# A change to a kernel

A Trainium2 kernel in Tile. Each change is traced through the code before it is run; then its result is given, and at the end why.

## The inputs

From the reference program:

~~~python
D_MODEL = 2048
BATCH = 1
SEQ = 1024
DEPTH = 1
D_MIX = D_MODEL
POOL_WIDTH = D_MIX // 2
SSM_WIDTH = D_MIX - POOL_WIDTH
POOL_WINDOWS = (2, 4, 8, 16)
N_POOL_GROUPS = len(POOL_WINDOWS)
POOL_GROUP = POOL_WIDTH // N_POOL_GROUPS
SSM_GROUP = 16
N_SSM_GROUPS = SSM_WIDTH // SSM_GROUP
SSM_STATE = 64
PLE_DIM = 256
EPS = 1e-6
DT_MIN = 1e-3
DT_MAX = 1e-1
A_RE_MAX = -1e-4
kernel_name = "hybrid_pool_s5_parallel_heads"
_drawn_inputs = setup_inputs
def setup_inputs(seed: int = 0) -> dict:
    key = jax.random.key(seed)
    ks = jax.random.split(key, 20)
    f32 = jnp.float32
    n = lambda k, shape, s: jax.random.normal(k, shape, f32) * s
    x = jax.random.normal(ks[0], (BATCH, SEQ, D_MODEL), f32)
    p = jax.random.normal(ks[1], (DEPTH, BATCH, SEQ, PLE_DIM), f32)
    norm_gain = 1.0 + n(ks[2], (DEPTH, D_MODEL), 0.02)
    w_in = n(ks[3], (DEPTH, D_MODEL, 2 * D_MIX), D_MODEL ** -0.5)
    w_pool = n(ks[4], (DEPTH, N_POOL_GROUPS, POOL_GROUP, POOL_GROUP), POOL_GROUP ** -0.5)
    pool_scale = 1.0 + n(ks[5], (DEPTH, POOL_WIDTH), 0.02)
    a_re = -0.5 + n(ks[6], (DEPTH, N_SSM_GROUPS, SSM_STATE), 0.01)
    a_im = (math.pi * jnp.arange(SSM_STATE, dtype=f32))[None, None, :] + n(
        ks[7], (DEPTH, N_SSM_GROUPS, SSM_STATE), 0.01)
    log_dt = jax.random.uniform(ks[8], (DEPTH, N_SSM_GROUPS), f32,
                                math.log(DT_MIN), math.log(DT_MAX))
    b_scale = (2.0 * SSM_GROUP) ** -0.5
    b_re = n(ks[9], (DEPTH, N_SSM_GROUPS, SSM_STATE, SSM_GROUP), b_scale)
    b_im = n(ks[10], (DEPTH, N_SSM_GROUPS, SSM_STATE, SSM_GROUP), b_scale)
    c_scale = SSM_STATE ** -0.5
    c_re = n(ks[11], (DEPTH, N_SSM_GROUPS, SSM_GROUP, SSM_STATE), c_scale)
    c_im = n(ks[12], (DEPTH, N_SSM_GROUPS, SSM_GROUP, SSM_STATE), c_scale)
    d_skip = n(ks[13], (DEPTH, SSM_WIDTH), 1.0)
    w_glu = n(ks[14], (DEPTH, SSM_WIDTH, 2 * SSM_WIDTH), SSM_WIDTH ** -0.5)
    w_out = n(ks[15], (DEPTH, D_MIX, D_MODEL), D_MIX ** -0.5)
    w_ple = n(ks[16], (DEPTH, PLE_DIM, D_MODEL), PLE_DIM ** -0.5)
    w_ple_gate = n(ks[17], (DEPTH, D_MODEL, D_MODEL), D_MODEL ** -0.5)
    final_gain = 1.0 + n(ks[18], (D_MODEL,), 0.02)
    return {"x": x, "p": p, "norm_gain": norm_gain, "w_in": w_in, "w_pool": w_pool,
            "pool_scale": pool_scale, "a_re": a_re, "a_im": a_im, "log_dt": log_dt,
            "b_re": b_re, "b_im": b_im, "c_re": c_re, "c_im": c_im, "d_skip": d_skip,
            "w_glu": w_glu, "w_out": w_out, "w_ple": w_ple, "w_ple_gate": w_ple_gate,
            "final_gain": final_gain}
def setup_inputs(seed=0):
    import zlib
    import numpy as np
    out = dict(_drawn_inputs(seed))
    spreads = {}
    factors = {'norm_gain': 5.666,
     'pool_scale': 22.026,
     'a_re': 64.0,
     'a_im': 41.92,
     'log_dt': 42.184,
     'b_re': 58.896,
     'b_im': 58.88,
     'c_re': 59.28,
     'c_im': 58.264,
     'final_gain': 8.054,
     'p': 7.946,
     'w_ple': 7.938,
     'w_ple_gate': 8.0}
    for name, (base, spread) in spreads.items():
        noise = np.random.default_rng([zlib.crc32(name.encode()), seed]).standard_normal(out[name].shape)
        drawn = base * np.exp(spread * noise) if base else spread * noise
        out[name] = __import__('jax').numpy.asarray(drawn.astype(out[name].dtype))
    for name, factor in factors.items():
        out[name] = (out[name] * factor).astype(out[name].dtype)
    return out
~~~

## The kernel

This version passes the check below. Parts that the changes do not touch are left out, as marked.

~~~python
from contextlib import ExitStack
import concourse.bass as bass
import concourse.tile as tile
from concourse import mybir
from concourse._compat import with_exitstack
from concourse.masks import make_identity
F32 = mybir.dt.float32
F32R = mybir.dt.float32r
I32 = mybir.dt.int32
AF = mybir.ActivationFunctionType
ALU = mybir.AluOpType
PSUM = bass.MemoryType.PSUM
DRAM = bass.MemoryType.DRAM
P = 128
L = 1024
HT = 512
D = 2048
KD = D // P
W = 1024
KW = W // P
G = 64
N = 64
C = 16
T = 8
NC = L // T
EPS = 1e-6
A_RE_MAX = -1e-4
MAGIC = 12582912.0
NAW = 4
LW = 1
S0 = 40
X0, X1, X2 = 4, 6, 12
NW = 6
@with_exitstack
def hybrid_trunk(ctx: ExitStack, tc: tile.TileContext, x, p, norm_gain, w_in, w_pool, pool_scale,
                 a_re, a_im, log_dt, b_re, b_im, c_re, c_im, d_skip, w_glu, w_out, w_ple,
                 w_ple_gate, final_gain, out):
    nc = tc.nc
    sp = nc.sync
    dve = nc.vector
    act = nc.scalar
    pool = nc.gpsimd
    pe = nc.tensor
    x = x[0]
    p = p[0, 0]
# ... lines 46 to 48 left out
    w_glu = w_glu[0].rearrange("(k p) c -> p k c", p=P)
    w_out = w_out[0].rearrange("(k p) c -> p k c", p=P)
    w_ple = w_ple[0].rearrange("(k p) c -> p k c", p=P)
    w_ple_gate = w_ple_gate[0].rearrange("(k p) c -> p k c", p=P)
    cst = ctx.enter_context(tc.tile_pool(name="cst", bufs=1))
    s_p = ctx.enter_context(tc.tile_pool(name="s_p", bufs=32))
    q_p = ctx.enter_context(tc.tile_pool(name="q_p", bufs=2))
    r_p = ctx.enter_context(tc.tile_pool(name="r_p", bufs=3))
    w_p = ctx.enter_context(tc.tile_pool(name="w_p", bufs=NW))
    st_p = ctx.enter_context(tc.tile_pool(name="st_p", bufs=11))
    mm_p = ctx.enter_context(tc.tile_pool(name="mm_p", bufs=4, space=PSUM))
    aux_p = ctx.enter_context(tc.tile_pool(name="aux_p", bufs=4, space=PSUM))
    dr = ctx.enter_context(tc.tile_pool(name="dr", bufs=1, space=DRAM))
    ctx.enter_context(tc.manual_schedule())
    xT_d = dr.tile([D, L], F32, name="xT_d")
    u_d = dr.tile([W, T, NC], F32, name="u_d")
    g_d = dr.tile([W, T, NC], F32, name="g_d")
    sg_d = dr.tile([W, L], F32, name="sg_d")
    pg_d = dr.tile([W, L], F32, name="pg_d")
    ya_d = dr.tile([W, L], F32, name="ya_d")
    h_d = dr.tile([D, L], F32, name="h_d")
    B_d = dr.tile([P, G, P], F32, name="B_d")
    L_d = dr.tile([P, G, P], F32, name="L_d")
    K_d = dr.tile([G * C * P + P], F32, name="K_d")
    def st(dt=F32, shape=(P, HT), name="st"):
        return st_p.tile(list(shape), dt, tag="st", name=name)
    def slot(name):
        return s_p.tile([P, 2, HT], F32R, tag="S", name=name)
    def aux(name="aux"):
        return aux_p.tile([P, HT], F32, tag="aux", name=name)
    def f(ap):
        return ap.bitcast(F32)
    def tt(eng, o, a, b, op):
        eng.tensor_tensor(out=o, in0=a, in1=b, op=op)
    def ts(eng, o, a, s1, op0, s2=None, op1=None):
        if op1 is None:
            eng.tensor_scalar(out=o, in0=a, scalar1=s1, scalar2=None, op0=op0)
        else:
            eng.tensor_scalar(out=o, in0=a, scalar1=s1, scalar2=s2, op0=op0, op1=op1)
    def stt(o, a, s, b, op0, op1):
        dve.scalar_tensor_tensor(out=o, in0=a, scalar=s, in1=b, op0=op0, op1=op1)
    ident = cst.tile([P, P], F32, name="ident")
    make_identity(nc, ident)
    ones = cst.tile([P, P], F32, name="ones")
    dve.memset(ones, 1.0)
    inv = cst.tile([P, 16], F32, name="inv")
    for i in range(16):
        pool.memset(inv[:, i:i + 1], 1.0 / (i + 1))
    sgn = cst.tile([P, 2], F32, name="sgn")
# ... lines 98 to 101 left out
    mhalf = cst.tile([P, 4], F32, name="mhalf")
    pool.memset(mhalf, -0.5)
    AR = cst.tile([P, 64], F32, name="AR")
    AI = cst.tile([P, 64], F32, name="AI")
    AR2 = cst.tile([P, 64], F32, name="AR2")
    AI2 = cst.tile([P, 64], F32, name="AI2")
    tA = cst.tile([P, 64], F32, name="tA")
    tB = cst.tile([P, 64], F32, name="tB")
    dT = cst.tile([64, 16], F32, name="dT")
    same = cst.tile([64, C], F32, name="same")
    parT = cst.tile([P, 24], F32, name="parT")
    mask = cst.tile([P, T], F32, name="mask")
# ... lines 114 to 117 left out
    rstd = cst.tile([P, L], F32, tag="rs", name="rstd")
    ssq = cst.tile([P, 2, 4, 9], F32, name="ssq")
    rs4 = cst.tile([P, 2, 4], F32, name="rs4")
    chunks = []
    steps = []
    def chunk(ap, nk):
        chunks.append({"ap": ap, "nk": nk, "raw": None, "last": None})
        return len(chunks) - 1
    def step(ch, kk, mats, pre=(), post=()):
        chunks[ch]["last"] = len(steps)
        steps.append({"ch": ch, "kk": kk, "mats": mats, "pre": list(pre), "post": list(post),
                      "w": None, "nw": 1, "dur": 1.28 * len(mats)})
    def wide_step(ch, mats, post=()):
        if ch is not None:
            chunks[ch]["last"] = len(steps)
        steps.append({"ch": ch, "kk": None, "mats": mats, "pre": [], "post": list(post),
                      "w": None, "nw": 0 if ch is None else 2, "dur": 0.64 * len(mats)})
    acts = {}
    banks = {}
    bg = []
    clock = [0.0, 0.0]
    late = []
    def store(o, i, n=1):
        late.append([n, o, i])
    def emit_stores(every=False):
        for e in list(late):
            e[0] -= 1
            if e[0] < 0 or every:
                late.remove(e)
                sp.dma_start(out=e[1], in_=e[2])
    def load(c):
        ch = chunks[c]
        ch["raw"] = r_p.tile([P, 4, P], F32, tag="raw", name="raw")
        o = ch["raw"][:, 0:ch["nk"]]
        if len(ch["ap"].shape) == 2:
            o = o.rearrange("p a c -> p (a c)")
        sp.dma_start(out=o, in_=ch["ap"])
    def split(s):
        sd = steps[s]
        if sd["ch"] is None:
            return
        if sd["kk"] is None:
            raw = chunks[sd["ch"]]["raw"].rearrange("p a c -> p (a c)")
            sd["w"] = split_wide(raw)
            return
        raw = chunks[sd["ch"]]["raw"][:, sd["kk"]:sd["kk"] + 2]
        w = w_p.tile([P, 2, 2, P], F32R, tag="w", name="w")
        act.copy(out=w[:, 0], in_=raw)
        tt(dve, w[:, 1], raw, f(w[:, 0]), ALU.subtract)
        sd["w"] = w
    def split_wide(raw):
        hi, lo = (w_p.tile([P, 2, 2, P], F32R, tag="w", name="w").rearrange(
            "p a b c -> p (a b c)") for _ in range(2))
        act.copy(out=hi, in_=raw)
        tt(dve, lo, raw, f(hi), ALU.subtract)
        return hi, lo
    def run_mats(s):
        sd = steps[s]
        w = sd["w"]
        if sd["kk"] is None:
            for key, new, ak, cols, wk, start, stop, *part in sd["mats"]:
                part = part[0] if part else slice(0, HT)
                if start:
                    banks[key] = new()
                hi, lo = w or acts[wk]
                a = acts[ak]
                for j, (ai, b) in enumerate(((0, hi), (0, lo), (1, hi))):
                    pe.matmul(out=banks[key][:, part], lhsT=a[:, ai, cols], rhs=b[:, part],
                              start=start and j == 0, stop=stop and j == 2)
            return
        for key, ks, start, stop in sd["mats"]:
            if start:
                banks[key] = mm_p.tile([P, HT], F32, tag="mm", name="mm")
        for i in range(2):
            for j, (wi, ai) in enumerate(((0, 0), (0, 1), (1, 0))):
                for key, ks, start, stop in sd["mats"]:
                    a = acts[ks[i]]
                    pe.matmul(out=banks[key], lhsT=w[:, wi, i], rhs=a[:, ai],
                              start=start and i == 0 and j == 0, stop=stop and i == 1 and j == 2)
    SA = 4
    state = {"split": 0, "load": 0}
    def emit_loads():
        while state["load"] < len(chunks):
            c = state["load"]
            if c >= 3 and chunks[c - 3]["last"] >= state["split"]:
                return
            load(c)
            state["load"] += 1
    def emit(s):
        emit_loads()
        emit_stores()
        while (state["split"] <= min(s + SA, len(steps) - 1)
               and sum(d["nw"] for d in steps[s:state["split"] + 1]) <= NW):
            ch = steps[state["split"]]["ch"]
            if ch is not None and ch >= state["load"]:
                emit_loads()
                if ch >= state["load"]:
                    break
            split(state["split"])
            state["split"] += 1
        sd = steps[s]
        for fn in sd["pre"]:
            fn()
        while clock[1] <= clock[0]:
# ... lines 222 to 225 left out
        run_mats(s)
        clock[0] += sd["dur"]
        for fn in sd["post"]:
            fn()
        sd["w"] = None
    def block(wap, ks, halves, akey, bkey, post):
        n = len(ks)
        for c0 in range(0, n, 4):
            nk = min(4, n - c0)
            ch = chunk(wap[:, c0:c0 + nk], nk)
            for kk in range(0, nk, 2):
                k = c0 + kk
                mats = [((bkey, h), [(akey(ks[k + i]), h) for i in range(2)], k == 0, k + 2 == n)
                        for h in halves]
                last = k + 2 == n
                step(ch, kk, mats, post=[(lambda h=h: post(h)) for h in halves] if last else ())
    xq = {}
    def x_load(h, j, half=None):
        def ld(o, c, n):
            sp.dma_start(out=o, in_=x[h * HT:(h + 1) * HT, c:c + n].rearrange(
                "(t q) c -> q t c", q=P))
        if h and j == 7:
            xq[h, j] = [st(name="xl").rearrange("p (t c) -> p t c", t=4) for _ in range(2)]
            for d in range(2):
                ld(xq[h, j][d], j * 256 + d * P, P)
            return
        if h:
            t = s_p.tile([P, 4, 256], F32, tag="S", name="xs")
        else:
            if j % 4 == 0 and not half:
                xq["t"] = q_p.tile([P, 4, 4, 256], F32, tag="Q", name="xq")
            t = xq["t"][:, j % 4]
        xq[h, j] = [t[:, :, 0:P], t[:, :, P:]]
        xq["w", h, j] = t
        if half is None:
            ld(t, j * 256, 256)
        else:
            ld(xq[h, j][half], j * 256 + half * P, P)
    def x_proc(h, j, ds=(0, 1)):
        for d in ds:
            xr = xq[h, j][d]
            k = 2 * j + d
            b = aux()
            for i in range(4):
                pe.transpose(b[:, i * P:(i + 1) * P], xr[:, i], ident)
            xt = st(name="xt")
            act.copy(out=xt, in_=b)
            sl = slot("hn")
            acts[("hn", k), h] = sl
            ts(dve, sl[:, 0], xt, parT[:, k:k + 1], ALU.mult)
            stt(sl[:, 1], xt, parT[:, k:k + 1], f(sl[:, 0]), ALU.mult, ALU.subtract)
            store(xT_d[k * P:(k + 1) * P, h * HT:(h + 1) * HT], xt, 2)
    def x_sq(h, j):
        junk = st(name="junk")
        xr = xq.pop((h, j))
        if h and j == 7:
            for i in range(4):
                for d in range(2):
                    act.activation(out=junk[:, 0:P], in_=xr[d][:, i], func=AF.Square,
                                   accum_out=ssq[:, h, i, j + d:j + d + 1])
            return
        w = xq.pop(("w", h, j))
        for i in range(4):
            act.activation(out=junk[:, 0:256], in_=w[:, i], func=AF.Square,
                           accum_out=ssq[:, h, i, j:j + 1])
    def x_rstd_a(h):
        dve.tensor_reduce(out=rs4[:, h], in_=ssq[:, h, :, 0:8 + h], axis=mybir.AxisListType.X, op=ALU.add)
        ts(dve, rs4[:, h], rs4[:, h], 1.0 / D, ALU.mult, EPS, ALU.add)
        tt(pool, rs4[:, h], rs4[:, h], mhalf, ALU.pow)
    def x_rstd_d(h):
        dg = st(name="dg")
        for i in range(4):
            ts(dve, dg[:, i * P:(i + 1) * P], ident, rs4[:, h, i:i + 1], ALU.mult)
        xq["dg", h] = dg
    def x_rstd_b(h):
        b = aux()
        dg = xq.pop(("dg", h))
        for i in range(4):
            pe.matmul(out=b[:, i * P:(i + 1) * P], lhsT=ones, rhs=dg[:, i * P:(i + 1) * P],
                      start=True, stop=True)
        act.copy(out=rstd[:, h * HT:(h + 1) * HT], in_=b)
    def rs(h):
        return rstd[:, h * HT:(h + 1) * HT]
    def u_post(mb):
        def post(h):
            o = st(name="u")
            b = banks.pop((("u", mb), h))
            tt(dve, o.rearrange("p (t k) -> p k t", t=T), b.rearrange("p (k t) -> p k t", t=T),
               rs(h).rearrange("p (k t) -> p k t", t=T), ALU.mult)
            store(u_d[mb * P:(mb + 1) * P, :, h * 64:(h + 1) * 64],
                  o.rearrange("p (t k) -> p t k", t=T))
        return post
    held = []
    def gate_post(nm, mb, dst):
        def post(h):
            b = banks.pop(((nm, mb), h))
            tt(dve, b, b, rs(h), ALU.mult)
            s = st(name="gs")
            act.activation(out=s, in_=b, func=AF.Sigmoid)
            held.append((s, b))
            if h:
                for i in range(2):
                    s, b = held.pop(0)
                    tt(dve, s, s, b, ALU.mult)
                    store(dst[mb * P:(mb + 1) * P, i * HT:(i + 1) * HT], s, 2)
        return post
    def hn_key(k):
        return ("hn", k)
    ALLK = list(range(KD))
    def in_cols(col):
        return w_in[:, :, col * P:(col + 1) * P]
    def u_raw(mb):
        o = xq["u", mb] = st(name="u")
        dve.tensor_copy(out=o.rearrange("p (t k) -> p k t", t=T),
                        in_=banks.pop((("u", mb), 0)).rearrange("p (k t) -> p k t", t=T))
    def u_scale(mb):
        o = xq.pop(("u", mb))
        ov = o.rearrange("p (t k) -> p t k", t=T)
        tt(dve, ov, ov, rs(0).rearrange("p (k t) -> p t k", t=T), ALU.mult)
        store(u_d[mb * P:(mb + 1) * P, :, 0:64], ov)
    NH = 4
# ... lines 347 to 363 left out
    for (h, j), at in first.items():
        at = max(1, at - X1)
# ... lines 366 to 371 left out
        at = first[h, 7] - 4
# ... lines 373 to 375 left out
    for mb in range(NH):
        steps[max(first[1, 0], first[0, 7] - X1 + 8) + mb]["pre"].append(lambda mb=mb: u_scale(mb))
    for mb in range(NH, KW):
        block(in_cols(16 + mb), ALLK, (0, 1), hn_key, ("u", mb), u_post(mb))
    pr = {}
    def wait(n):
        for _ in range(n):
            yield
    def both(*gens):
        gens = list(gens)
        while gens:
            gens = [g for g in gens if next(g, "end") != "end"]
            yield
    def ss_prep():
        qa = q_p.tile([P, 4096], F32, tag="Q", name="qa")
        qb = q_p.tile([P, 4096], F32, tag="Q", name="qb")
        PR = qa[:, 0:576].rearrange("p (i g) -> p i g", i=9)
        PI = qa[:, 576:1152].rearrange("p (i g) -> p i g", i=9)
# ... lines 394 to 405 left out
        sp.dma_start(out=tmp[:, 0], in_=log_dt[0].partition_broadcast(P))
        nb = qb[0:64, 0:2048].rearrange("g (q c) -> g q c", c=C)
        for r, src in enumerate((b_re, b_im)):
# ... lines 409 to 503 left out
        def bc(v):
            return v.unsqueeze(2).to_broadcast([P, G, C])
# ... lines 506 to 514 left out
    def bc4(v, g0):
        return v[:, g0:g0 + 4].unsqueeze(2).to_broadcast([P, 4, T, C])
    def pw(v, g0, i0):
        return v[:, i0:i0 + T, g0:g0 + 4].rearrange("p i g -> p g i").unsqueeze(3).to_broadcast(
            [P, 4, T, C])
# ... lines 520 to 545 left out
        sp.dma_start(out=K_d[G * C * P:].unsqueeze(0), in_=z[0:1, 0:P])
# ... lines 547 to 576 left out
        parts, bank = None, None
# ... lines 578 to 627 left out
    V = {}
    def u_rows(dst, g0):
        sp.dma_start(out=dst.rearrange("p (g k) -> p g k", g=4),
                     in_=u_d.rearrange("(g c) t k -> (c t) g k", c=C)[:, g0:g0 + 4])
    def ss_v():
        for i in range(2):
            V[i] = q_p.tile([P, 64, 64], F32, tag="Q", name="V")
        tiles = {}
        def ld(g0):
            if g0 < G:
                bt = st(name="vb")
                ut = st(name="vu")
                sp.dma_start(out=bt.rearrange("p (g m) -> p g m", g=4), in_=B_d[:, g0:g0 + 4])
                u_rows(ut, g0)
                tiles[g0] = bt, ut
# ... lines 643 to 646 left out
        for g0 in range(0, G, 4):
# ... lines 648 to 665 left out
            yield
    def cmul(eng, cur, prev, ar, ai, t1, t2):
        tt(eng, t1, prev, ar, ALU.mult)
        n = len(prev.shape)
        a, b = ("p (r c) -> p r c", 1) if n == 2 else ("p k (r c) -> p k r c", 2)
        sw = prev.rearrange(a, r=2)
        sw = sw[:, ::-1] if n == 2 else sw[:, :, ::-1]
        tt(eng, t2.rearrange(a, r=2), sw, ai.rearrange(a, r=2), ALU.mult)
        tt(eng, cur, cur, t1, ALU.add)
        tt(eng, cur, cur, t2, ALU.add)
    def bulk(eng, cur, prev):
        n = cur.shape[1]
        t1 = st(name="t1")[:, 0:n * 64].rearrange("p (k c) -> p k c", c=64)
        t2 = st(name="t2")[:, 0:n * 64].rearrange("p (k c) -> p k c", c=64)
        cmul(eng, cur, prev, AR.unsqueeze(1).to_broadcast([P, n, 64]),
             AI.unsqueeze(1).to_broadcast([P, n, 64]), t1, t2)
# ... lines 682 to 705 left out
        tiles = {}
        def ld(g0):
            if g0 >= G:
                return
            ttl, ut, lt = (st(name=nm) for nm in ("yt", "yu", "yl"))
            kr = K_d[g0 * C * P:]
            sp.dma_start(out=ttl.rearrange("p (g m) -> p g m", g=4),
                         in_=bass.AP(tensor=kr.tensor, offset=kr.offset,
                                     ap=[[C, P], [C * P, 4], [1, P]]))
            u_rows(ut, g0)
            sp.dma_start(out=lt.rearrange("p (g m) -> p g m", g=4), in_=L_d[:, g0:g0 + 4])
            tiles[g0] = [lt, ttl, ut]
        def mask_t(g0):
            if g0 >= G:
                return
            tm = st(name="ytm")
            tt(pool, tm.rearrange("p (g c i) -> p g i c", g=4, i=T),
               tiles[g0][1].rearrange("p (g i c) -> p g i c", g=4, i=T),
               mask.unsqueeze(1).unsqueeze(3).to_broadcast([P, 4, T, C]), ALU.mult)
            tiles[g0][1] = tm
# ... lines 726 to 778 left out
    def ssm():
        yield from ss_prep()
        yield from both(ss_b(), ss_l())
        yield
        yield from ss_v()
        yield from ss_scan()
        yield from ss_y()
    steps[S0]["pre"].append(lambda: bg.append(ssm()))
    for mb in range(KW):
        block(in_cols(24 + mb), ALLK, (0, 1), hn_key, ("sg", mb), gate_post("sg", mb, sg_d))
    for mb in range(KW):
        block(in_cols(8 + mb), ALLK, (0, 1), hn_key, ("pg", mb), gate_post("pg", mb, pg_d))
    pw_t = {}
    def pool_start(gi):
        pw_t["f", gi] = q_p.tile([P, 4, L], F32, tag="Q", name="pf")
    def v_post(mb):
        def post(h):
            if ("f", mb // 2) not in pw_t:
                pool_start(mb // 2)
            b = banks.pop((("pi", mb), h))
            v = pw_t["f", mb // 2][:, mb % 2, h * HT:(h + 1) * HT]
            tt(dve, v, b, rs(h), ALU.mult)
        return post
    def pool_win(gi, m):
# ... lines 803 to 805 left out
        src = v
# ... lines 807 to 825 left out
        if m == 0:
            pw_t["r", gi] = q_p.tile([P, 2, 2, L], F32R, tag="Q", name="pd")
# ... lines 828 to 835 left out
    def pg_load(mb):
        for h in range(2):
            pgt[mb, h] = st(name="pgt")
            sp.dma_start(out=pgt[mb, h], in_=pg_d[mb * P:(mb + 1) * P, h * HT:(h + 1) * HT])
    def ya_post(mb):
        def post(h):
            b = banks.pop((("pm", mb), h))
            g = pgt.pop((mb, h))
            stt(g, b, parT[:, 16 + mb:17 + mb], g, ALU.mult, ALU.mult)
            store(ya_d[mb * P:(mb + 1) * P, h * HT:(h + 1) * HT], g)
        return post
    def in_block(mb, halves=(0, 1)):
        block(in_cols(mb), ALLK, halves, hn_key, ("pi", mb), v_post(mb))
        if 1 in halves:
            steps[-1]["post"].append(lambda: bg.append(pool_win(mb // 2, mb % 2)))
    def pool_mm(gi):
        for m in range(2):
            mb = 2 * gi + m
            s0 = len(steps)
            wv = w_pool[gi].rearrange("(k q) c -> q k c", q=P)[:, :, m * P:(m + 1) * P]
            block(wv, [2 * gi, 2 * gi + 1], (0, 1), lambda k: ("pd", k), ("pm", mb), ya_post(mb))
            steps[s0 - 1]["pre"].append(lambda mb=mb: pg_load(mb))
    in_block(6)
    in_block(7)
# ... lines 860 to 867 left out
    pool_mm(0)
    i_last0 = len(steps)
    in_block(2, (1,))
    in_block(3, (1,))
    i_last1 = len(steps)
    ygt = {}
    def gT_load(ct, h):
        t = st(name="gt")
        sp.dma_start(out=t.rearrange("p (t k) -> p t k", t=T),
                     in_=g_d[ct * P:(ct + 1) * P, :, h * 64:(h + 1) * 64])
        ygt[ct, h] = t
    def gT_split(ct, h):
        t = ygt.pop((ct, h)).rearrange("p (t k) -> p t k", t=T)[:, ::-1]
        sl = slot("g")
        acts[("g", ct), h] = sl
        hi = sl[:, 0].rearrange("p (k t) -> p t k", t=T)
        lo = sl[:, 1].rearrange("p (k t) -> p t k", t=T)
        act.copy(out=hi, in_=t)
        tt(dve, lo, t, f(hi), ALU.subtract)
    def glu_post_b(j):
        def post(h):
            b = banks.pop((("gb", j), h))
            s = st(name="sb")
            act.activation(out=s, in_=b, func=AF.Sigmoid)
            tt(pool, s, s, ygt.pop(("sg", j, h)), ALU.mult)
            ygt["s", j, h] = s
        return post
    def glu_post_a(j):
        def post(h):
            a = banks.pop((("ga", j), h))
            s = ygt.pop(("s", j, h))
            tt(dve, s, a, s, ALU.mult)
            sl = slot("yb")
            acts[("yb", j), h] = sl
            act.copy(out=sl[:, 0], in_=s)
            tt(dve, sl[:, 1], s, f(sl[:, 0]), ALU.subtract)
        return post
    def sg_load(j, h):
        ygt["sg", j, h] = st(name="sgt")
        sp.dma_start(out=ygt["sg", j, h], in_=sg_d[j * P:(j + 1) * P, h * HT:(h + 1) * HT])
    GK = list(range(KW))
    def glu(j, halves):
        s0 = len(steps)
        block(w_glu[:, :, W + j * P:W + (j + 1) * P], GK, halves, lambda k: ("g", k), ("gb", j),
              glu_post_b(j))
        block(w_glu[:, :, j * P:(j + 1) * P], GK, halves, lambda k: ("g", k), ("ga", j),
              glu_post_a(j))
        for h in halves:
            steps[s0]["pre"].append(lambda h=h: sg_load(j, h))
    i_glu = len(steps)
    glu(0, (0,))
    glu(1, (0,))
    pool_mm(1)
    i_glu1 = len(steps)
    glu(0, (1,))
    glu(1, (1,))
    i_glu2 = len(steps)
    for j in range(2, KW):
        glu(j, (0, 1))
    for i in range(2 * KW):
        at = i_last0 - 8 + 3 * i // 2
        steps[at]["pre"].append(lambda i=i: gT_load(i % KW, i // KW))
        steps[max(at + 3, i_last0 + i)]["pre"].append(lambda i=i: gT_split(i % KW, i // KW))
    yat = {}
    def ya_load(ct, h):
        yat[ct, h] = st(name="yat")
        sp.dma_start(out=yat[ct, h], in_=ya_d[ct * P:(ct + 1) * P, h * HT:(h + 1) * HT])
    def ya_split(ct, h):
        t = yat.pop((ct, h))
        if h == 0:
            if ct % 4 == 0:
                yat["q", ct // 4] = q_p.tile([P, 4, 2, HT], F32R, tag="Q", name="yaq")
            sl = yat["q", ct // 4][:, ct % 4]
        else:
            sl = slot("ya")
        acts[("ya", ct), h] = sl
        act.copy(out=sl[:, 0], in_=t)
        tt(dve, sl[:, 1], t, f(sl[:, 0]), ALU.subtract)
    for ct in range(KW):
        steps[i_glu2 + 8 + 2 * ct]["pre"].append(lambda ct=ct: ya_load(ct, 0))
        steps[i_glu2 + 10 + 2 * ct]["pre"].append(lambda ct=ct: ya_split(ct, 0))
    xtl = {}
    def xt_load(mb, h):
        xtl[mb, h] = st(name="xtl")
        sp.dma_start(out=xtl[mb, h], in_=xT_d[mb * P:(mb + 1) * P, h * HT:(h + 1) * HT])
    def h_post(mb):
        def post(h):
            b = banks.pop((("h", mb), h))
            t = xtl.pop((mb, h))
            tt(dve, t, b, t, ALU.add)
            store(h_d[mb * P:(mb + 1) * P, h * HT:(h + 1) * HT], t)
        return post
    YK = [("ya", k) for k in range(KW)] + [("yb", k) for k in range(KW)]
    def o_block(mb, halves):
        block(w_out[:, :, mb * P:(mb + 1) * P], YK, halves, lambda k: k, ("h", mb), h_post(mb))
        for h in halves:
            steps[-3]["pre"].append(lambda h=h: xt_load(mb, h))
    i_c = len(steps)
    for h in range(2):
        for mb in range(3):
            o_block(mb, (h,))
    for ct in range(KW):
        steps[i_c + 2 * ct]["pre"].append(lambda ct=ct: ya_load(ct, 1))
        steps[i_c + 2 * ct + 2]["pre"].append(lambda ct=ct: ya_split(ct, 1))
    for mb in range(3, KD - 3):
        o_block(mb, (0, 1))
    i_c2 = len(steps)
    for h in range(2):
        for mb in range(KD - 3, KD):
            o_block(mb, (h,))
    i_d = len(steps)
    hl = {}
    def h_load(k, h):
        hl[k, h] = st(name="hl")
        sp.dma_start(out=hl[k, h], in_=h_d[k * P:(k + 1) * P, h * HT:(h + 1) * HT])
    def h_split(k, h):
        t = hl.pop((k, h))
        sl = slot("h")
        acts[("h", k), h] = sl
        act.copy(out=sl[:, 0], in_=t)
        tt(dve, sl[:, 1], t, f(sl[:, 0]), ALU.subtract)
    def p_load(k, h):
        hl["p", k, h] = st(name="pl")
        sp.dma_start(out=hl["p", k, h].rearrange("q (t c) -> q t c", t=4),
                     in_=p[h * HT:(h + 1) * HT, k * P:(k + 1) * P].rearrange(
                         "(t q) c -> q t c", q=P))
    def p_proc(k, h):
        t = hl.pop(("p", k, h))
        b = aux()
        for i in range(4):
            pe.transpose(b[:, i * P:(i + 1) * P], t[:, i * P:(i + 1) * P], ident)
        sl = slot("p")
        acts[("p", k), h] = sl
        act.copy(out=sl[:, 0], in_=b)
        tt(dve, sl[:, 1], b, f(sl[:, 0]), ALU.subtract)
    fin = {}
    o4 = cst.tile([P, 2, 4], F32, name="o4")
    CG = 4
    GW = D // CG
    def fg_load():
        t = cst.tile([P, L], F32, tag="rs", name="fg")
        sp.dma_start(out=t, in_=final_gain[0:L].partition_broadcast(P))
        fin["fg"] = [t[:, 0:GW], t[:, GW:]] + [st(name="fg") for _ in range(2)]
        for i in range(2):
            sp.dma_start(out=fin["fg"][2 + i],
                         in_=final_gain[L + i * GW:L + (i + 1) * GW].partition_broadcast(P))
    def nat(h, tb):
        return fin["nat", h][tb // 2][:, tb % 2]
    def hs_pre(k, h):
        hs = st(name="hs")
        a = acts[("h", k), h]
        tt(pool, hs, f(a[:, 0]), f(a[:, 1]), ALU.add)
        fin["hs", k, h] = hs
    def back(k, h):
        if k == 0:
            fin["nat", h] = [q_p.tile([P, 2, D], F32, tag="Q", name="nat") for _ in range(2)]
        hs = fin.pop(("hs", k, h))
        if k % 4 == 0:
            fin["b"] = [aux("bk") for _ in range(4)]
        for tb in range(4):
            pe.transpose(fin["b"][tb][:, (k % 4) * P:(k % 4 + 1) * P],
                         hs[:, tb * P:(tb + 1) * P], ident)
    def back_copy(cg, h):
        for tb in range(4):
            o = nat(h, tb)[:, cg * GW:(cg + 1) * GW]
            if tb % 2:
                dve.tensor_copy(out=o, in_=fin["b"][tb])
            else:
                act.copy(out=o, in_=fin["b"][tb])
        del fin["b"]
    def sig(cg, h, tb, part=slice(0, HT)):
        if part.start == 0:
            fin["s", tb] = st(name="sig")
        b = banks.pop(("dg", cg, h, tb, part.start))
        act.activation(out=fin["s", tb][:, part], in_=b[:, part], func=AF.Sigmoid)
    def join(cg, h, tb, part=slice(0, HT)):
        s = fin["s", tb][:, part]
        tt(dve, s, banks["dp", cg, h, tb][:, part], s, ALU.mult)
        o = nat(h, tb)[:, cg * GW + part.start:cg * GW + part.stop]
        tt(dve, o, s, o, ALU.add)
    def squares(cg, h, tb):
        o = nat(h, tb)[:, cg * GW:(cg + 1) * GW]
        act.activation(out=fin.pop(("s", tb)), in_=o, func=AF.Square,
                       accum_out=ssq[:, h, tb, cg:cg + 1])
        if not (h and cg == CG - 1):
            tt(pool, o, o, fin["fg"][cg], ALU.mult)
    def norm(h, tb):
        r = o4[:, h, tb:tb + 1]
        dve.tensor_reduce(out=r, in_=ssq[:, h, tb, 0:CG], axis=mybir.AxisListType.X, op=ALU.add)
        ts(dve, r, r, 1.0 / D, ALU.mult, EPS, ALU.add)
        tt(pool, r, r, mhalf[:, 0:1], ALU.pow)
        return r
    def final(h):
        for tb in range(4):
            r = norm(h, tb)
            for j in range(2):
                o = nat(h, tb)[:, j * 1024:(j + 1) * 1024]
                if j:
                    act.activation(out=o, in_=o, func=AF.Identity, scale=r)
                else:
                    ts(dve, o, o, r, ALU.mult)
            store(out[h * HT + tb * P:h * HT + (tb + 1) * P], nat(h, tb))
            yield
    def last(tb):
        n = nat(1, tb)
        r = norm(1, tb)
        o = n[:, 3 * GW:]
        stt(o, o, r, fin["fg"][3], ALU.mult, ALU.mult)
        act.activation(out=n[:, 0:2 * GW], in_=n[:, 0:2 * GW], func=AF.Identity, scale=r)
        o = n[:, 2 * GW:3 * GW]
        ts(dve, o, o, r, ALU.mult)
        sp.dma_start(out=out[HT + tb * P:HT + (tb + 1) * P], in_=n)
    def last_part(i):
        part = slice(i * 256, (i + 1) * 256)
# ... lines 1082 to 1092 left out
        stt(r, ssq[:, 1, 3, 4:5], 1.0 / D, r, ALU.mult, ALU.add)
        tt(pool, r, r, mhalf[:, 0:1], ALU.pow)
        for c in (2, 0, 1, 3):
            o = n[:, c * GW:(c + 1) * GW]
            if c == 2:
                ts(dve, o, o, r, ALU.mult)
            elif c == 3:
                stt(o, o, r, fin["fg"][3], ALU.mult, ALU.mult)
            else:
                act.activation(out=o, in_=o, func=AF.Identity, scale=r)
            sp.dma_start(out=out[L - P:, c * GW:(c + 1) * GW], in_=o)
    def wide(cg, h):
        return w_ple_gate[:, :, cg * GW:(cg + 1) * GW]
    def tok(tb):
        return slice(tb * P, (tb + 1) * P)
    def mm():
        return mm_p.tile([P, HT], F32, tag="mm", name="mm")
    def embed(cg, h):
        for k in range(2):
            wide_step(chunk(w_ple[:, k, cg * GW:(cg + 1) * GW], 4),
                      [(("dp", cg, h, tb), aux, (("p", k), h), tok(tb), None, k == 0, k == 1)
                       for tb in range(4)])
    for h in range(2):
        for cg in range(CG):
            s0 = len(steps)
            if h and cg == CG - 1:
                break
            for k in range(KD):
                wide_step(chunk(w_ple_gate[:, k, cg * GW:(cg + 1) * GW], 4),
                          [(("dg", cg, h, tb, 0), mm, (("h", k), h), tok(tb), None, k == 0,
                            k == KD - 1) for tb in range(4)],
                          post=[lambda tb=tb, cg=cg, h=h: sig(cg, h, tb) for tb in range(4)]
                          if k == KD - 1 else ())
            embed(cg, h)
            steps[-1]["post"].extend([lambda tb=tb, cg=cg, h=h: join(cg, h, tb)
                                      for tb in range(4)])
            at = s0 + (9 if h and cg == 0 else 2)
            for i in range(4):
                k = 4 * cg + i
                steps[at + i]["pre"].append(lambda k=k, h=h: hs_pre(k, h))
                steps[at + i + 1]["pre"].append(lambda k=k, h=h: back(k, h))
            steps[at + 5]["pre"].append(lambda cg=cg, h=h: back_copy(cg, h))
    i_e = len(steps)
    cg = CG - 1
    for tb in range(4):
        for part in ([slice(0, HT)] if tb < 3 else [slice(0, 256), slice(256, HT)]):
            for c0 in range(0, KD, 4):
                wide_step(None, [(("dg", cg, 1, tb, part.start), mm, (("h", c0 + i), 1), tok(tb),
                                  ("wl", c0 + i), c0 + i == 0, c0 + i == KD - 1, part)
                                 for i in range(4)])
            if tb == 3:
                steps[-1]["post"].append(lambda i=part.start // 256: last_part(i))
            else:
                steps[-1]["post"].append(lambda tb=tb: sig(cg, 1, tb))
                if tb:
                    steps[-1]["post"].extend([lambda tb=tb: join(cg, 1, tb),
                                              lambda tb=tb: squares(cg, 1, tb),
                                              lambda tb=tb: last(tb)])
        if tb == 0:
            embed(cg, 1)
            steps[-1]["post"].extend([lambda: join(cg, 1, 0), lambda: squares(cg, 1, 0),
                                      lambda: last(0)])
    for i in range(4):
        k = 4 * cg + i
# ... lines 1157 to 1159 left out
    for n in range(2 * CG - 1):
        for tb in range(4):
            steps[i_d + 18 * (n + 1) + tb // 2]["pre"].append(
                lambda n=n, tb=tb: squares(n % CG, n // CG, tb))
    wl = {}
    def wl_load(k):
        wl[k] = st(name="wlr")
        sp.dma_start(out=wl[k], in_=w_ple_gate[:, k, cg * GW:])
    def wl_split(k):
        raw = wl.pop(k)
        if k < 14:
            sl = slot("wl")
            hi, lo = sl[:, 0], sl[:, 1]
        elif k == 14:
            hi, lo = st(F32R, name="wlh"), st(F32R, name="wll")
        else:
            acts["wl", k] = split_wide(raw)
            return
        acts["wl", k] = hi, lo
        act.copy(out=hi, in_=raw)
        tt(dve, lo, raw, f(hi), ALU.subtract)
    i_d1 = i_d + 18 * CG
    for k in range(KD):
        at = i_d1 + 2 + 3 * k if k < 14 else i_d1 + 48 + 2 * (k - 14)
        steps[at]["pre"].append(lambda k=k: wl_load(k))
        steps[min(at + 3, i_e) if k < 15 else i_e]["pre"].append(lambda k=k: wl_split(k))
    steps[i_d + 6]["pre"].append(fg_load)
    steps[i_d1 + 2]["pre"].append(lambda: bg.append(final(0)))
    for k in range(2):
        steps[i_c2 + 4 * k]["pre"].append(lambda k=k: p_load(k, 0))
        steps[i_c2 + 4 * k + 3]["pre"].append(lambda k=k: p_proc(k, 0))
    for k in range(KD):
        at = i_c2 + 8 + k if k < 6 else i_c2 + 24 + 1 + k
        steps[at]["pre"].append(lambda k=k: h_load(k, 0))
        steps[at + 3]["pre"].append(lambda k=k: h_split(k, 0))
    for k in range(2):
        steps[i_d1 - 12 + 2 * k]["pre"].append(lambda k=k: p_load(k, 1))
        steps[i_d1 - 9 + 2 * k]["pre"].append(lambda k=k: p_proc(k, 1))
    for k in range(KD):
        at = i_d + 10 + 3 * k if k < 14 else i_d1 - 13 + (k - 14) * 2
        steps[at]["pre"].append(lambda k=k: h_load(k, 1))
        steps[at + 2]["pre"].append(lambda k=k: h_split(k, 1))
    par = st(name="par")[0:16, 0:P]
    psc = st(name="psc")[0:8, 0:P]
    dsk = st(name="dsk")[0:16, 0:64]
    x_load(0, 0, 0)
    load(0)
    sp.dma_start(out=par, in_=norm_gain[0].rearrange("(k p) -> k p", p=P))
    x_load(0, 0, 1)
    state["load"] = 1
    emit_loads()
    x_load(0, 1)
    sp.dma_start(out=dsk, in_=d_skip[0].rearrange("(k p) -> k p", p=64))
    sp.dma_start(out=psc, in_=pool_scale[0].rearrange("(k p) -> k p", p=P))
    for j in range(2, X0):
        x_load(0, j)
    b0 = aux()
    pe.transpose(b0[:, 0:16], par, ident[0:16, 0:16])
    dve.tensor_copy(out=parT[:, 0:16], in_=b0[:, 0:16])
    x_proc(0, 0, (0,))
# ... lines 1220 to 1222 left out
    def rest():
        b0 = aux()
        pe.transpose(b0[:, 0:8], psc, ident[0:8, 0:8])
        pe.transpose(b0[:, 8:16], mk, ident[0:T, 0:T])
        dve.tensor_copy(out=parT[:, 16:24], in_=b0[:, 0:8])
        dve.tensor_copy(out=mask, in_=b0[:, 8:16])
        b1 = aux()
        pe.transpose(b1[0:64, 0:16], dsk, ident[0:16, 0:16])
        dve.tensor_copy(out=dT, in_=b1[0:64, 0:16])
        dve.tensor_reduce(out=same, in_=ident[0:64, 0:64].rearrange("p (g c) -> p c g", c=C),
                          axis=mybir.AxisListType.X, op=ALU.add)
    steps[8]["pre"].append(rest)
    for s in range(len(steps)):
        emit(s)
    assert not bg, "state-space work left over"
    emit_stores(True)
_INS = ["x", "p", "norm_gain", "w_in", "w_pool", "pool_scale", "a_re", "a_im", "log_dt", "b_re",
        "b_im", "c_re", "c_im", "d_skip", "w_glu", "w_out", "w_ple", "w_ple_gate", "final_gain"]
_OUTS = [((1, 1024, 2048), "float32")]
def kernel(**inputs):
# ... lines 1243 to 1249 left out
    for name in _INS:
        a = _np.ascontiguousarray(inputs[name])
        arrays[f"in_{name}_dram"] = a
        args.append(nc.dram_tensor(f"in_{name}_dram", a.shape, _mybir.dt.from_np(a.dtype),
                                   kind="ExternalInput").ap())
    for i, (shape, dtype) in enumerate(_OUTS):
        dt = _mybir.dt.from_np(_np.dtype(dtype))
        args.append(nc.dram_tensor(f"out_{i}_dram", shape, dt, kind="ExternalOutput").ap())
# ... lines 1258 to 1263 left out
~~~

## The check

Each version is built for the chip and then run in the instruction-level simulator with its race detector on. The run must end, and the outputs must be finite and agree with the reference within bounds. A version can fail by a data race, a semaphore race, a deadlock, NaN or inf, wrong values, a read of memory that it has not written, or a refusal by the build. The simulator fills memory that was never written with NaN and refuses most reads of bytes that still belong to an earlier tile. Tile gives a tile its slot at its first write; tiles of one tag take their slots in the order in which the code first writes them, while other ready work may be reordered; a deadlock over slots is found when the kernel is built.

## Change 1, to the kernel above

~~~diff
--- before.py
+++ after.py
@@ -66,6 +66,8 @@
     sg_d = dr.tile([W, L], F32, name="sg_d")
     pg_d = dr.tile([W, L], F32, name="pg_d")
     ya_d = dr.tile([W, L], F32, name="ya_d")
+    yb_d = dr.tile([W, L], F32, name="yb_d")
+    cm_d = dr.tile([2, 4, 4 * P, HT], F32, name="cm_d")
     h_d = dr.tile([D, L], F32, name="h_d")
     B_d = dr.tile([P, G, P], F32, name="B_d")
     L_d = dr.tile([P, G, P], F32, name="L_d")
@@ -154,7 +156,15 @@
         sp.dma_start(out=o, in_=ch["ap"])
     def split(s):
         sd = steps[s]
-        if sd["ch"] is None:
+        if sd["ch"] is None and sd["kk"] is None:
+            return
+        if sd["kk"] == "s":
+            src = sd["src"]()
+            w = [w_p.tile([P, 2, 2, P], F32R, tag="w", name="w").rearrange(
+                "p a b c -> p (a b) c") for _ in range(2)]
+            act.copy(out=w[0], in_=src)
+            tt(dve, w[1], src, f(w[0]), ALU.subtract)
+            sd["w"] = w
             return
         if sd["kk"] is None:
             raw = chunks[sd["ch"]]["raw"].rearrange("p a c -> p (a c)")
@@ -174,6 +184,18 @@
     def run_mats(s):
         sd = steps[s]
         w = sd["w"]
+        if sd["kk"] == "s":
+            key, new, slab, prod, stop = sd["mats"]
+            if new:
+                banks[key] = new()
+            n = 0
+            for kp in range(4):
+                a = acts[slab, prod, kp]
+                for wi, ai in ((0, 0), (0, 1), (1, 0)):
+                    pe.matmul(out=banks[key], lhsT=w[wi][:, kp], rhs=a[:, ai],
+                              start=bool(new) and n == 0, stop=n == 11, skip_group_check=True)
+                    n += 1
+            return
         if sd["kk"] is None:
             for key, new, ak, cols, wk, start, stop, *part in sd["mats"]:
                 part = part[0] if part else slice(0, HT)
@@ -239,6 +261,78 @@
                         for h in halves]
                 last = k + 2 == n
                 step(ch, kk, mats, post=[(lambda h=h: post(h)) for h in halves] if last else ())
+    def mm():
+        return mm_p.tile([P, HT], F32, tag="mm", name="mm")
+    PRODS = ("11", "12", "s2", "s3", "s1", "s4", "22")
+    def unit_load(u, w, ks, c1, c2):
+        u["raw"] = q_p.tile([P, 2, 4, 2, 256], F32, tag="Q", name="wq")
+        for kh in range(2):
+            k0 = ks + 4 * kh
+            if c2 == c1 + 256:
+                sp.dma_start(out=u["raw"][:, kh].rearrange("p k n c -> p k (n c)"),
+                             in_=w[:, k0:k0 + 4, c1:c1 + 512])
+            else:
+                for n, c in enumerate((c1, c2)):
+                    sp.dma_start(out=u["raw"][:, kh, :, n], in_=w[:, k0:k0 + 4, c:c + 256])
+    def unit(u, name, slab, post):
+        def quad(kh, n):
+            return u["raw"][:, kh, :, n]
+        def sums(i):
+            if i == 2:
+                u["t3"] = s_p.tile([P, 4, 256], F32, tag="S", name="t3")
+                tt(dve, u["t3"], quad(1, 1), quad(0, 1), ALU.subtract)
+            elif i == 3:
+                tt(dve, quad(0, 1), quad(0, 1), quad(0, 0), ALU.subtract)
+            elif i == 4:
+                tt(dve, quad(0, 0), quad(0, 0), u["t3"], ALU.add)
+            elif i == 8:
+                tt(dve, quad(1, 0), quad(1, 0), quad(0, 0), ALU.subtract)
+        wq = {"11": lambda: quad(0, 0), "12": lambda: quad(1, 0), "s2": lambda: quad(0, 0),
+              "s3": lambda: u["t3"], "s1": lambda: quad(0, 1), "s4": lambda: quad(1, 1),
+              "22": lambda: quad(1, 0)}
+        bank = {"11": "a", "12": "f", "s2": "a", "s3": "e", "s1": "a", "s4": "a", "22": "e"}
+        new = {"11": mm, "12": mm, "s3": aux}
+        s0 = len(steps)
+        for i, prod in enumerate(PRODS):
+            for b in range(2):
+                def src(prod=prod, b=b, i=2 * i + b):
+                    sums(i)
+                    return wq[prod]()[:, :, b * P:(b + 1) * P]
+                steps.append({"ch": None, "kk": "s", "src": src, "pre": [], "w": None, "nw": 2,
+                              "mats": ((name, bank[prod], b), new.get(prod), slab, prod, None),
+                              "post": [lambda prod=prod, b=b: post(prod, b)], "dur": 2.72})
+        return s0
+    cmt = {}
+    def pair(src, i, h):
+        return src[i * P:(i + 1) * P, h * HT:(h + 1) * HT]
+    def sums_load(j, src, kp, pr_):
+        q = [s_p.tile([P, 2, HT], F32, tag="S", name="cq") for _ in range(2)]
+        cmt["q", j, kp] = q
+        for h in range(2):
+            for i in range(2):
+                sp.dma_start(out=q[h][:, i], in_=pair(src, pr_[i], h))
+    def sums_make(j, kp):
+        q = cmt.pop(("q", j, kp))
+        a11, a12, a21, a22 = q[0][:, 0], q[0][:, 1], q[1][:, 0], q[1][:, 1]
+        s1 = st(name="cs")
+        tt(dve, s1, a21, a22, ALU.add)
+        tt(dve, a21, a11, a21, ALU.subtract)
+        tt(dve, a11, s1, a11, ALU.subtract)
+        tt(dve, a12, a12, a11, ALU.subtract)
+        for i, t in enumerate((s1, a11, a21, a12)):
+            store(cm_d[j, i, kp * P:(kp + 1) * P], t, 2)
+    def comb_load(j, src, prod, kp, pr_):
+        sl = cmt[j, prod, kp] = slot("cb")
+        if prod[0] == "s":
+            i = cm_d[j, int(prod[1]) - 1, kp * P:(kp + 1) * P]
+        else:
+            i = pair(src, pr_[int(prod[1]) - 1], int(prod[0]) - 1)
+        sp.dma_start(out=f(sl[:, 1]), in_=i)
+    def comb_split(slab, j, prod, kp):
+        sl = cmt.pop((j, prod, kp))
+        acts[slab, prod, kp] = sl
+        act.copy(out=sl[:, 0], in_=f(sl[:, 1]))
+        tt(dve, sl[:, 1], f(sl[:, 1]), f(sl[:, 0]), ALU.subtract)
     xq = {}
     def x_load(h, j, half=None):
         def ld(o, c, n):
@@ -897,10 +991,7 @@
             a = banks.pop((("ga", j), h))
             s = ygt.pop(("s", j, h))
             tt(dve, s, a, s, ALU.mult)
-            sl = slot("yb")
-            acts[("yb", j), h] = sl
-            act.copy(out=sl[:, 0], in_=s)
-            tt(dve, sl[:, 1], s, f(sl[:, 0]), ALU.subtract)
+            store(pair(yb_d, j, h), s)
         return post
     def sg_load(j, h):
         ygt["sg", j, h] = st(name="sgt")
@@ -928,54 +1019,57 @@
         at = i_last0 - 8 + 3 * i // 2
         steps[at]["pre"].append(lambda i=i: gT_load(i % KW, i // KW))
         steps[max(at + 3, i_last0 + i)]["pre"].append(lambda i=i: gT_split(i % KW, i // KW))
-    yat = {}
-    def ya_load(ct, h):
-        yat[ct, h] = st(name="yat")
-        sp.dma_start(out=yat[ct, h], in_=ya_d[ct * P:(ct + 1) * P, h * HT:(h + 1) * HT])
-    def ya_split(ct, h):
-        t = yat.pop((ct, h))
-        if h == 0:
-            if ct % 4 == 0:
-                yat["q", ct // 4] = q_p.tile([P, 4, 2, HT], F32R, tag="Q", name="yaq")
-            sl = yat["q", ct // 4][:, ct % 4]
-        else:
-            sl = slot("ya")
-        acts[("ya", ct), h] = sl
-        act.copy(out=sl[:, 0], in_=t)
-        tt(dve, sl[:, 1], t, f(sl[:, 0]), ALU.subtract)
-    for ct in range(KW):
-        steps[i_glu2 + 8 + 2 * ct]["pre"].append(lambda ct=ct: ya_load(ct, 0))
-        steps[i_glu2 + 10 + 2 * ct]["pre"].append(lambda ct=ct: ya_split(ct, 0))
     xtl = {}
-    def xt_load(mb, h):
+    def xt_load(src, mb, h):
         xtl[mb, h] = st(name="xtl")
-        sp.dma_start(out=xtl[mb, h], in_=xT_d[mb * P:(mb + 1) * P, h * HT:(h + 1) * HT])
-    def h_post(mb):
-        def post(h):
-            b = banks.pop((("h", mb), h))
-            t = xtl.pop((mb, h))
-            tt(dve, t, b, t, ALU.add)
-            store(h_d[mb * P:(mb + 1) * P, h * HT:(h + 1) * HT], t)
+        sp.dma_start(out=xtl[mb, h], in_=pair(src, mb, h))
+    def o_post(n, cg):
+        def post(prod, b):
+            name = ("o", n, cg)
+            for which, c, h, last in {"11": (("a", 0, 0, 0),), "12": (("f", 0, 0, 1),),
+                                      "s2": (("a", 0, 1, 0),), "s3": (("e", 1, 1, 0),),
+                                      "s1": (("a", 1, 1, 1),), "s4": (("a", 1, 0, 1),),
+                                      "22": (("e", 0, 1, 1),)}[prod]:
+                mb = 4 * cg + 2 * c + b
+                t = xtl[mb, h]
+                tt(dve, t, banks[name, which, b], t, ALU.add)
+                if last:
+                    store(pair(h_d, mb, h), t)
+                    del xtl[mb, h]
         return post
-    YK = [("ya", k) for k in range(KW)] + [("yb", k) for k in range(KW)]
-    def o_block(mb, halves):
-        block(w_out[:, :, mb * P:(mb + 1) * P], YK, halves, lambda k: k, ("h", mb), h_post(mb))
-        for h in halves:
-            steps[-3]["pre"].append(lambda h=h: xt_load(mb, h))
-    i_c = len(steps)
-    for h in range(2):
-        for mb in range(3):
-            o_block(mb, (h,))
-    for ct in range(KW):
-        steps[i_c + 2 * ct]["pre"].append(lambda ct=ct: ya_load(ct, 1))
-        steps[i_c + 2 * ct + 2]["pre"].append(lambda ct=ct: ya_split(ct, 1))
-    for mb in range(3, KD - 3):
-        o_block(mb, (0, 1))
-    i_c2 = len(steps)
-    for h in range(2):
-        for mb in range(KD - 3, KD):
-            o_block(mb, (h,))
+    units = []
+    for n in range(2):
+        for cg in range(4):
+            u = {}
+            s0 = unit(u, ("o", n, cg), ("y", n), o_post(n, cg))
+            units.append((u, s0))
+            for at, c, h in ((0, 0, 0), (4, 0, 1), (6, 1, 1), (10, 1, 0)):
+                for b in range(2):
+                    i = max(s0 + at + b - 3, units[0][1] - 2)
+                    steps[i]["pre"].append(lambda mb=4 * cg + 2 * c + b, h=h, n=n: xt_load(
+                        h_d if n else xT_d, mb, h))
+    i_c = units[0][1]
     i_d = len(steps)
+    for i, (u, s0) in enumerate(units):
+        at = i_c - 10 if i == 0 else units[i - 1][1] + 2
+        steps[at]["pre"].append(lambda u=u, i=i: unit_load(
+            u, w_out, 8 * (i // 4), 512 * (i % 4), 512 * (i % 4) + 256))
+    prs = [[(kp, kp + 4) for kp in range(4)]] * 2
+    for j, src in ((0, ya_d), (1, yb_d)):
+        for kp in range(4):
+            at = i_glu2 + 4 + 6 * kp if j == 0 else i_c + 4 + 7 * kp
+            steps[at]["pre"].append(lambda j=j, src=src, kp=kp: sums_load(j, src, kp, prs[j][kp]))
+            steps[at + 3]["pre"].append(lambda j=j, kp=kp: sums_make(j, kp))
+        for i, prod in enumerate(PRODS):
+            for kp in range(4):
+                if j == 0:
+                    at = i_glu2 + 30 + 4 * i + kp if i < 4 else i_c + 2 + (4 * (i - 4) + kp) // 2
+                else:
+                    at = units[3][1] + 2 * i + 4 + kp // 2
+                steps[at - 2]["pre"].append(lambda j=j, src=src, prod=prod, kp=kp: comb_load(
+                    j, src, prod, kp, prs[j][kp]))
+                steps[at]["pre"].append(lambda j=j, prod=prod, kp=kp: comb_split(
+                    ("y", j), j, prod, kp))
     hl = {}
     def h_load(k, h):
         hl[k, h] = st(name="hl")
@@ -1105,8 +1199,6 @@
         return w_ple_gate[:, :, cg * GW:(cg + 1) * GW]
     def tok(tb):
         return slice(tb * P, (tb + 1) * P)
-    def mm():
-        return mm_p.tile([P, HT], F32, tag="mm", name="mm")
     def embed(cg, h):
         for k in range(2):
             wide_step(chunk(w_ple[:, k, cg * GW:(cg + 1) * GW], 4),
@@ -1185,13 +1277,14 @@
         steps[min(at + 3, i_e) if k < 15 else i_e]["pre"].append(lambda k=k: wl_split(k))
     steps[i_d + 6]["pre"].append(fg_load)
     steps[i_d1 + 2]["pre"].append(lambda: bg.append(final(0)))
+    u7 = units[7][1]
     for k in range(2):
-        steps[i_c2 + 4 * k]["pre"].append(lambda k=k: p_load(k, 0))
-        steps[i_c2 + 4 * k + 3]["pre"].append(lambda k=k: p_proc(k, 0))
+        steps[u7 - 4 + k]["pre"].append(lambda k=k: p_load(k, 0))
+        steps[u7 + 2 + k]["pre"].append(lambda k=k: p_proc(k, 0))
     for k in range(KD):
-        at = i_c2 + 8 + k if k < 6 else i_c2 + 24 + 1 + k
-        steps[at]["pre"].append(lambda k=k: h_load(k, 0))
-        steps[at + 3]["pre"].append(lambda k=k: h_split(k, 0))
+        at = u7 + 5 + 2 * k // 3 if k < 12 else i_d + 1 + k - 12
+        steps[at - 3 if k < 12 else at]["pre"].append(lambda k=k: h_load(k, 0))
+        steps[at if k < 12 else at + 3]["pre"].append(lambda k=k: h_split(k, 0))
     for k in range(2):
         steps[i_d1 - 12 + 2 * k]["pre"].append(lambda k=k: p_load(k, 1))
         steps[i_d1 - 9 + 2 * k]["pre"].append(lambda k=k: p_proc(k, 1))
~~~

### Trace

1. The hunks in order.
- DRAM tiles `yb_d` [W, L] and `cm_d` [2, 4, 512, 512] are added.
- `split`: a kind `"s"` takes two "w" tiles, viewed [P, 4, P].
- `run_mats`: a kind `"s"` issues 12 matmuls into one bank.
- `mm` moves up. `unit_load` (tag Q), `unit` (t3, tag S), `sums_load`/`sums_make` (S, st, `cm_d`) and `comb_load`/`comb_split` (S) are added.
- `glu_post_a` stores to `yb_d` and makes no "yb" slot.
- The ya loads and o_blocks give way to 8 units of 14 steps, with xtl tiles and `o_post`.
- p and h loads for half 0 are re-timed from `u7`.

2. Algebra. With a11, a12 (half 0) and a21, a22 (half 1), `sums_make` gives s1 = a21+a22, then a21 := a11−a21 (s3), a11 := s1−a11 (s2), a12 := a12−s2 (s4). Each value is read before it is overwritten. The stored tuple `(s1, a11, a21, a12)` is s1..s4, and `int(prod[1]) - 1` matches.
Weights, b_kn = quad(k, n): i=2 makes t3 = b22−b12, i=3 makes quad(0,1) = b12−b11 = t1, i=4 makes quad(0,0) = b11+t3 = t2, i=8 makes quad(1,0) = b21−t2.
Product "11" splits at i=0,1, "12" at 2,3, "s2" at 4,5, "s3" at 6,7, "s1" at 8,9, "s4" at 10,11, "22" at 12,13. No quad is overwritten before its original has been split or, for quad(0,1), read into t3.

3. Outputs. Bank a holds p1, then p1+s2t2, then plus s1t1, then plus s4b22. Bank f holds a12b21. Bank e holds s3t3, then plus a22(b21−t2).
- (c0, h0) gets a after "11" plus f.
- (c0, h1) gets a after "s2" plus the final e.
- (c1, h1) gets e after "s3" plus a after "s1".
- (c1, h0) gets a after "s4".
These are the four Winograd results, sign included. K rows: `k0 = ks + 4*kh` pairs with `(kp, kp + 4)`, and n=0 is ya while n=1 is yb, as the old YK order had it. The second pass adds onto `h_d`. Closed.

4. PSUM. Is the partial read legal, and does accumulation continue? `start=bool(new) and n == 0` clears bits only on a tile's first product; later products use start False on set bits. The Trainium skill's PSUM page allows a synchronised read of a partial sum in mid-group. Each group has its own bank. DVE's read and PE's next write of that tile are ordered by Tile's dependencies. `skip_group_check=True` is there for the reopened group; its handling is not printed.
mm: a0, a1, f0, f1 fill four. The next unit's a0 comes at +14, after f's read at +2/+3 and a's at +10/+11. aux: e0, e1 from +6; `p_proc` at u7+2 and u7+3 and "bk" at i_d+3 fit four.

5. "w" tiles. NW = 6 and nw = 2, so three unit steps are held. At s = i_c−4 the sum is 4·1+2 = 6, so step i_c splits there; `unit_load` ran at i_c−10. Shapes: quad [P,4,256], slice [P,4,128], w [P,4,128], lhsT [P,P], rhs [P,512] F32R.
Q tag, two slots of 16 KiB: unit i loads at units[i−1]+2, when unit i−2 is fully split. "nat" at i_d+3 follows the last split.

6. S tag, 32 slots. g holds 16 until i_c−1.
- j=0 pairs load at i_glu2+4, 10, 16, 22; make comes at +3, and `store(..., 2)` is issued at +6, so two are live at a time.
- The last of these is stored in `emit(i_glu2+28)`, before that step's `pre` loads the first comb. Sixteen combs arrive by +43: 16+16 = 32. i_c = i_glu2 + 6·8 = +48.
- Is t3 a 33rd? Its i=2 split happens in emit(i_c), since emit(i_c−1) stops at 1+2+2 = 5. By then g's last matmuls have been emitted, so g can be released.
- Twelve more combs load at i_c..i_c+5, giving 28. With t3 1 and cq 2 that is 31. The j=1 pairs load at i_c+4, 11, 18, 25, each stored at +6 and so before the next.

7. Handover at unit 3. Product i of slab 0 last runs at u3+2i+1; slab 1's product i loads at u3+2i+2 and +3. Four freed, then two and two taken: the count never exceeds 28 plus t3. Slab 1's last split is at u3+17 and its use at u3+26.
At unit 7, p slots come at +2, +3 and h slots from +5. At +5: 28−8+1+2+2 = 25. At +12: 28−24+2+12 = 18. Closed.

8. st tag, 11 slots. Per unit, live spans from load to issued store: (c0,h0) [−3+b, 4+b) (in unit 0 the b=0 load is held to −2), (c0,h1) [1+b, 14+b), (c1,h1) [3+b, 10+b), (c1,h0) [7+b, 12+b). The peak is 6 at +8; `cs` adds 1 in early units.
Unit 7 is the tight one. h loads go at u7+2+2k//3 and splits three steps later. After +7, k=5..8 are live (4). At +8, xt_load brings xtl to 6, total 10; the split of k=5 precedes the loads of k=9 and 10, because the lists are appended in k order: 6+3+2 = 11. That equals the limit. At +9 it falls to 10. At +4: 5+5 = 10. The p tiles are gone by +3. No deadlock follows.
In the D phase the leftover xtl, three or four hl, two hs and two fg stay below 11.

9. DRAM sources.
- `yb_d` row j=7 is posted at i_c−1 and stored in emit(i_c+1); the first read is at i_c+4, rows 3 and 7 only at i_c+25.
- `ya_d` is complete before i_glu2+4, its last blocks being pool_mm(1) before i_glu1.
- `cm_d[0]` is last stored at i_glu2+28; its first s-read is at i_glu2+36. `cm_d[1]` is last stored at i_c+31; u3 = i_c+42.
- `h_d` k=11 (unit 6) is stored by u7−1 and read at u7+9. k=14, 15 half 0 are stored by i_d−1 and read from i_d+3. Half 1 of the last unit is stored by i_d+1 and read after i_d+10.
Every store is emitted before its read, and the tiles belong to `dr`, so Tile orders them.

10. `comb_split`: DMA fills `f(sl[:, 1])`; ACT rounds into sl[:,0]; DVE writes sl[:,1] in place through an F32R output at identical addresses. All matmul bytes end as F32R writes. A builder that objects to the earlier F32 write is not shown by any printed line. DVE, ACT and DMA touch only SBUF and DRAM here, except `o_post`, whose `tensor_tensor` has one PSUM input, within the skill's one-PSUM-input limit.

11. Names and closures. `mm` is defined before `unit` and still reaches `wide_step`. `cg` is rebound later to CG−1 before `wl_load` runs. `src` binds prod, b, i by default, and the lambdas bind u, n, kp. `emit` is partly left out (bg and clock only); new steps have "dur", "post" and "nw". `YK`, `yat` and `i_c2` have no printed user left.

12. Weighing. No fault was found. The riskiest new access is the h load at u7+8, exactly filling the 11 st slots; it closes because `h_split` of k=5 precedes the loads in that step's list. Next is the S handover at i_c, closed by g's last matmuls preceding t3. What remains is strictness over reopened groups and the F32 view. A pass is forecast.

Verdict before the run: it passes the check (chance of passing: 77 in 100).

### Result

The version passed the check. It also gave the right result on a Trainium2 chip.

## Why change 1 passed

A near version deadlocked:

~~~text
DeadlockException: Deadlock detected!
Tile cq_9726 (needed by I-9729, InstDMACopy from kernel.py::313) is waiting for a slot of tag 'S' of pool 's_p' (bufs=32); all of that tag's slots are held by cb_8667, cb_8687, cb_8715, cb_8739, cb_8761, cb_8781, cb_8809, cb_8831, cb_8856, cb_8876, cb_8904, cb_8928, cb_8950, cb_8970, cb_8999, cb_9016, cb_9079, cb_9082, cb_9112, cb_9115, cb_9146, cb_9149, cb_9176, cb_9179, cb_9207, cb_9210, cb_9231, cb_9234, cq_9618, cq_9619, cq_9725, t3_9719.
If the tiles on a line above must be live at the same time, raise bufs= for their tag or give some of them another tag.
  line 1353, in kernel: with _tile.TileContext(nc) as tc:
~~~

From that version to this one:

~~~diff
--- before.py
+++ after.py
@@ -323,16 +323,15 @@
             store(cm_d[j, i, kp * P:(kp + 1) * P], t, 2)
     def comb_load(j, src, prod, kp, pr_):
-        t = cmt[j, prod, kp] = st(name="ct")
+        sl = cmt[j, prod, kp] = slot("cb")
         if prod[0] == "s":
             i = cm_d[j, int(prod[1]) - 1, kp * P:(kp + 1) * P]
         else:
             i = pair(src, pr_[int(prod[1]) - 1], int(prod[0]) - 1)
-        sp.dma_start(out=t, in_=i)
+        sp.dma_start(out=f(sl[:, 1]), in_=i)
     def comb_split(slab, j, prod, kp):
-        t = cmt.pop((j, prod, kp))
-        sl = slot("cb")
+        sl = cmt.pop((j, prod, kp))
         acts[slab, prod, kp] = sl
-        act.copy(out=sl[:, 0], in_=t)
-        tt(dve, sl[:, 1], t, f(sl[:, 0]), ALU.subtract)
+        act.copy(out=sl[:, 0], in_=f(sl[:, 1]))
+        tt(dve, sl[:, 1], f(sl[:, 1]), f(sl[:, 0]), ALU.subtract)
     xq = {}
     def x_load(h, j, half=None):
@@ -1059,6 +1058,5 @@
     for j, src in ((0, ya_d), (1, yb_d)):
         for kp in range(4):
-            at = i_glu2 + 4 + 5 * kp if j == 0 else units[kp // 2][1] + 5 + 5 * (kp % 2) + 4 * (
-                kp // 2)
+            at = i_glu2 + 4 + 6 * kp if j == 0 else i_c + 4 + 7 * kp
             steps[at]["pre"].append(lambda j=j, src=src, kp=kp: sums_load(j, src, kp, prs[j][kp]))
             steps[at + 3]["pre"].append(lambda j=j, kp=kp: sums_make(j, kp))
@@ -1066,7 +1064,7 @@
             for kp in range(4):
                 if j == 0:
-                    at = i_glu2 + 30 + 4 * i + kp if i < 4 else i_c + (4 * (i - 4) + kp) // 2
+                    at = i_glu2 + 30 + 4 * i + kp if i < 4 else i_c + 2 + (4 * (i - 4) + kp) // 2
                 else:
-                    at = units[3][1] + 2 * i + 2 + kp // 2
+                    at = units[3][1] + 2 * i + 4 + kp // 2
                 steps[at - 2]["pre"].append(lambda j=j, src=src, prod=prod, kp=kp: comb_load(
                     j, src, prod, kp, prs[j][kp]))
~~~

A tight place is tag 'S': 32 slots while slab 0's 28 "cb" slots, all taken by i_c+5, stay live until unit 3 frees them product by product. Each unit adds one `t3`, and each yb pair adds two "cq". One pair at a time gives 28+1+2 = 31; two pairs beside a `t3` give 33.

What keeps it right is `i_c + 4 + 7 * kp`. `sums_make` comes 3 steps after the load, and `store(..., 2)` issues 3 steps after that, before that step's `pre` list. Loads fall at i_c+4, 11, 18, 25 and the stores at i_c+10, 17, 24, 31, so pairs never overlap.

The near version placed kp=2 at `units[1][1]`+9 and kp=3 at +14, which is step 0 of unit 2. The kp=2 stores were due at +15. The message lists 28 cb, cq_9618, cq_9619, t3_9719 and cq_9725, which is 32, with cq_9726 waiting. It does not name kp, but these are likely kp=2 and kp=3, with unit 2's `t3` split just before the load. The earlier overlap at i_c+10 fits, because unit 0's `t3` is last read at i_c+5: 28+4 = 32.

The rule is in the message: the tag's slots, all held, cannot serve another tile. The counts come from the code.

The trace in hindsight. The forecast was right. Step 6 decided it: it counted 28 combs, `t3` 1 and cq 2 as 31, and closed the pair overlap with "each stored at +6 and so before the next". The near message shows that this spacing is what matters. Step 12 ranked the 11 st slots at u7+8 as riskiest; that count is right (6+3+2), but the near failure came on tag 'S'.

The D-phase sentence of step 8 is an incomplete tally: it leaves out the four `sig` tiles. The result settles that the build found no deadlock there. It also settles step 10's doubt over the F32 view and step 4's over the reopened groups, in the simulator and, by the stated chip result, in values on trn2.

To carry over. When staging tiles share a tag with long-lived operands, count each one from its first write to the delayed store that frees it, and check that the next load comes after that store wherever another temporary of the tag is live.
